# A change to a kernel

A Trainium2 kernel in raw Bass. Each change is traced through the code before it is run; then its result is given, and at the end why.

## The inputs

From the reference program:

~~~python
D_MODEL = 1024
BATCH = 1
SEQ = 512
DEPTH = 2
HEAD_DIM = 64
BLOCK = 128
A_Q_HEADS = 8
A_KV_HEADS = 2
A_WINDOW = 128
B_Q_HEADS = 8
B_KV_HEADS = 2
CMP_LEN = 32
CMP_STRIDE = 16
CMP_HIDDEN = 128
SLC_LEN = 64
N_SLC = 16
N_LOCAL_SLC = 2
B_WINDOW = 512
D_FF = 2816
CONV_WIDTH = 3
ROPE_THETA = 10000.0
EPS = 1e-6
TINY = 1e-30
A_WIDTH = A_Q_HEADS * HEAD_DIM
A_KV_WIDTH = A_KV_HEADS * HEAD_DIM
B_WIDTH = B_Q_HEADS * HEAD_DIM
B_KV_WIDTH = B_KV_HEADS * HEAD_DIM
N_NSA_GATES = 3 * B_Q_HEADS
IN_SIZES = (A_WIDTH, A_KV_WIDTH, A_KV_WIDTH,
            B_WIDTH, B_KV_WIDTH, B_KV_WIDTH, B_KV_WIDTH, B_KV_WIDTH, B_KV_WIDTH, B_KV_WIDTH,
            N_NSA_GATES, D_MODEL, D_MODEL)
IN_COLS = sum(IN_SIZES)
N_A_LAYERS = DEPTH // 2
N_B_LAYERS = DEPTH - N_A_LAYERS
DN_HEADS = 8
DN_HEAD_DIM = D_MODEL // DN_HEADS
DN_WIDTH = DN_HEADS * DN_HEAD_DIM
CONV_K = 4
DN_CHUNK = 64
DA_HEADS = 8
DA_HEAD_DIM = D_MODEL // (2 * DA_HEADS)
DA_V_DIM = 2 * DA_HEAD_DIM
Q_BLOCK = 128
def setup_inputs(seed=0):
    out = dict(first_inputs(seed))
    for name, value in second_inputs(seed + 1).items():
        if name != "x":
            out[name + "_2"] = value
    return out
def setup_inputs(seed=0):
    import zlib
    import numpy as np
    out = dict(_drawn_inputs(seed))
    spreads = {}
    factors = {'cmp_b1': 3.075,
     'ffn_conv_b': 3.242,
     'a_norm_w_2': 6.255,
     'b_lambda_2': 7.12,
     'b_subln_w_2': 6.424}
    for name, (base, spread) in spreads.items():
        noise = np.random.default_rng([zlib.crc32(name.encode()), seed]).standard_normal(out[name].shape)
        drawn = base * np.exp(spread * noise) if base else spread * noise
        out[name] = __import__('jax').numpy.asarray(drawn.astype(out[name].dtype))
    for name, factor in factors.items():
        out[name] = (out[name] * factor).astype(out[name].dtype)
    return out
~~~

## The kernel

This version passes the check below. Parts that the changes do not touch are left out, as marked.

~~~python
from contextlib import ExitStack, contextmanager
import math
import numpy as np
import concourse.bass as bass
from concourse import mybir
F32 = mybir.dt.float32
I32 = mybir.dt.int32
U32 = mybir.dt.uint32
F32R = mybir.dt.float32r
ALU = mybir.AluOpType
ACT = mybir.ActivationFunctionType
AX = mybir.AxisListType.X
P = 128
T = 512
NT = T // P
D = 1024
KD = D // P
LAYERS = 2
HD = 64
R = 8
HIGHS = 2
# ... lines 22 to 29 left out
SCALE = HD ** -0.5
# ... lines 31 to 34 left out
PAD = FIRST_SLOTS - LAYERS * sum(S_LAYER)
# ... lines 36 to 69 left out
class Sequence:
    def __init__(self, eng, settled, old, new, *channels):
        self.eng, self.settled, self.old, self.new = eng, settled, old, new
# ... lines 73 to 79 left out
    def step(self, mark=None, ch=None, inc=1):
        ch = ch or self.chief
        self.n[ch] = self.n.get(ch, 0) + inc
        if mark:
            self.new.marks[self.tag + mark] = {ch: (self.n[ch], [name for name, _ in self.loops])}
        return inc
# ... lines 86 to 88 left out
    def value(self, ch, n, loops, back=None):
# ... lines 90 to 105 left out
    def at(self, mark, of=None, back=None, first=False):
        counts = self.old.marks.get(self.tag + mark) or self.old.marks.get(mark)
        if counts is None:
            return 1
        ch = of or next(iter(counts))
        n, loops = counts[ch]
        return self.value(ch, n, [] if first else loops, back)
    def so_far(self, ch=None):
        ch = ch or self.chief
        return self.value(ch, self.n[ch], [name for name, _ in self.loops])
    def following(self, ch, plus=1):
# ... lines 117 to 135 left out
        for ch, n in self.n.items():
# ... lines 137 to 139 left out
    def count_of(self, tile, low, high):
        self.eng.sem_inc(self.settled, 1)
        return self.eng.value_load(tile, min_val=low, max_val=high)
def build(nc, ins, out, old, new):
    ctx = ExitStack()
    with ctx:
        def sb(name, shape, dt=F32):
            return ctx.enter_context(nc.sbuf_tensor(name, shape, dt))
        def semaphore(name):
            return ctx.enter_context(nc.semaphore(name))
        pe_done, act_done, dve_done, pool_done = (semaphore(n) for n in ("pe_done", "act_done", "dve_done", "pool_done"))
        slot_used = semaphore("slot_used")
        weights_cast, weights_split = semaphore("weights_cast"), semaphore("weights_split")
        settled = semaphore("settled")
        const_in, positions_in, gains_in, small_in, result_out = (
            semaphore(n) for n in ("const_in", "positions_in", "gains_in", "small_in", "result_out"))
        x_in = [semaphore(f"x_in{k}") for k in range(KD)]
        rows_gathered, rows_scattered, rows_written = (
            [semaphore(f"{n}{i}") for i in range(2)] for n in ("rows_gathered", "rows_scattered", "rows_written"))
        rows_back = [semaphore(f"rows_back{t}") for t in range(NT)]
        slot_in = [semaphore(f"slot_in{r}") for r in range(R)]
        expert_in = [[semaphore(f"expert_in{m}_{p}") for p in range(SLOTS_JOB)] for m in range(2)]
        (expert_used, expert_cast, expert_split, rows_turned, rows_high, rows_low, gate_silu, hidden_made,
         hidden_turned, hidden_high, hidden_low, output_out, gather_number, scatter_number) = (
            [semaphore(f"{n}{m}") for m in range(2)]
# ... lines 165 to 167 left out
        psum = ctx.enter_context(nc.psum_tensor("psum", [P, 8, 512], F32))
        const = sb("const", [P, CC_COLS])
        def cc(name):
            return const[:, CC[name][0]:CC[name][1]]
        ident, ones, perm = cc("ident"), cc("ones"), cc("perm")
# ... lines 173 to 188 left out
        ring_r = nc.alloc_sbuf_tensor_at("ring_rounded", [P, R * D], F32R, offset=nc.sbuf_base - 4 * R * D) \
            .rearrange("p (a c) -> p a c", a=R)
        x = sb("x", [P, KD, T])
        ARENA = 37464
        arena = sb("arena", [P, ARENA])
        arena_start = nc.sbuf_base - 4 * ARENA
        def rounded(name, part):
            tiles, cols = part.shape[1:]
            twin = nc.alloc_sbuf_tensor_at(name, [P, tiles * cols], F32R, offset=arena_start + 4 * part.offset)
            return twin.rearrange("p (a c) -> p a c", a=tiles)
        used = [0]
        def take(*dims):
# ... lines 201 to 204 left out
            part = arena[:, start:start + n]
            if len(dims) > 1:
                letters = "abcd"[:len(dims)]
                part = part.rearrange(f"p ({' '.join(letters)}) -> p {' '.join(letters)}",
# ... lines 209 to 216 left out
        sq = sigb
# ... lines 218 to 226 left out
        cosT, sinT, rs = take(T), take(T), take(T)
# ... lines 228 to 246 left out
        highs = rounded("highs", arena[:, ARENA - HIGHS * D:].rearrange("p (a c) -> p a c", a=HIGHS))
# ... lines 248 to 257 left out
        def two_highs(name, part):
            both_ = rounded(name, part.rearrange("p (a b) t -> p a (b t)", b=2))
            return [both_[:, i, :] for i in range(2)]
# ... lines 261 to 284 left out
        xh = rounded("x_part0", take(KD, T))
        xl = [rounded(f"x_low{k}", (take(T) if k < 4 else z_slot(k)).unsqueeze(1))[:, 0] for k in range(KD)]
        late = arena[:, late_start:late_start + 8 * T].rearrange("p (a t) -> p a t", t=T)
        kd_b, vb_b, X_b = ([take(T), late[:, 2 * n], late[:, 2 * n + 1]] for n in range(3))
        K_b, T1_b, tg_b = ([take(T) for _ in range(n)] for n in (3, 2, 2))
        lt_b, M_b = ([take(T), late[:, 6 + n]] for n in range(2))
        K0_b, dm_b, osq_b = (take(T) for _ in range(3))
# ... lines 292 to 295 left out
        zo_high = [rounded(f"zo_high{g}", q_of(g).unsqueeze(1))[:, 0] for g in range(DH)]
        zo_low = [rounded(f"zo_low{g}", z_of(g).unsqueeze(1))[:, 0] for g in range(DH)]
# ... lines 298 to 306 left out
        assert used[0] <= ARENA - HIGHS * D
        used[0] = 0
        sq3 = take(KD, T)
        kda = take(KD, T)
        vda = take(NT, D)
        qda = take(KD, T)
        oda = take(KD, T)
        osq = take(KD, T)
        xlow3 = take(KD, T)
        pda = take(6, T)
        ptd = take(2, T)
        rs3 = take(T)
# ... lines 319 to 326 stand in the diff
        sq4 = ehigh[:, 0:4].rearrange("p a (b t) -> p (a b) t", t=T)
        htm = ehigh[:, 4:8]
        yt = ehigh[:, 8:12]
        y2 = ew[:, 0:8].rearrange("p (a b) c -> p a b c", b=2)
        rs4 = ew[:, 8, 0:T]
        lg = take(NT, 36)
        rt_all = take(6 * NT, 32)
        rt = [rt_all[:, NT * i:NT * i + NT] for i in range(6)]
        rc = take(24, NT)
# ... lines 336 to 351 left out
        ew_r, ehigh_r = ([rounded(f"{name}_r{p}", part[:, p:p + 1])[:, 0] for p in range(SLOTS_JOB)]
                         for name, part in (("ew", ew), ("ehigh", ehigh)))
        xT_high_r, xT_low_r, hT_high_r, hT_low_r = (rounded(n, v) for n, v in (
# ... lines 355 to 360 left out
        CHAIN = [(j, kind, qt, [k for k in (qt - 1, qt) if k >= 0] if kind == "A" else list(range(qt + 1)))
                 for j in range(4) for qt in range(NT) for kind in ("A", "cmp", "slc", "win")]
        NP = len(CHAIN)
        KEYS = {"A": 0, "slc": 1, "win": 2}
        def bank_of_tile(r):
            return r if r < 5 else (r - 5) % 4
        def bank_before(r):
            return r - 5 if r < 9 else r - 4
        LAST_PAIR_LAST = (0, 1, 2, 4, 5, 6, 3, 7)
# ... lines 370 to 382 stand in the diff
            _, kind, _, kts = CHAIN[p]
            return NC if kind == "cmp" else P * len(kts)
        @blk.sync
        def _(sp):
            seq = Sequence(sp, settled, old, new, "dma_const", "dma_pos", "dma_gains", "dma_x", "dma_out", "dma_small")
            apart = SM["gains"][1]
            sp.dma_start(small[:, 0:apart], ins["small"][0][:, 0:apart]).then_inc(gains_in, 16)
            for k in range(KD):
                sp.dma_start(x[:, k, :], ins["xT"][:, k, :]).then_inc(x_in[k], 16)
# ... lines 392 to 399 left out
            for r in range(4, R):
# ... lines 401 to 403 left out
            def used(turn, r):
                sp.wait_ge(slot_used, turn * R + (r + 1))
            def fill(i0, i1):
                with sp.Fori(i0, i1) as i:
                    for r in range(R):
                        used(i, r)
                        sp.dma_start(ring[:, r, :], wstream[bass.ds(i * R + r, 1)]
                                     .rearrange("o p n -> (o p) n")).then_inc(slot_in[r], 16)
            def fill_experts(m):
# ... lines 413 to 423 left out
                first = expert(0)
# ... lines 425 to 456 left out
        def _(pool):
            seq = Sequence(pool, settled, old, new, "pool", "dma_g0", "dma_g1", "dma_y0", "dma_y1")
            pool.sem_inc(pool_done, seq.step(inc=16))
# ... lines 460 to 512 left out
            def at(table):
                return bass.IndirectOffsetOnAxis(ap=table, axis=0)
            for m in ("m0", "m1"):
                pool.wait_ge(dve_done, seq.at(f"{m}.start"))
                pool.sem_inc(settled, 1)
# ... lines 518 to 524 left out
                pool.wait_ge(slot_used, seq.at(f"{m}.ex.begin.pe", of="slot"))
# ... lines 526 to 530 left out
                def number(dst, table, job, numbered):
                    pool.sem_inc(settled, 1)
                    pool.tensor_copy(dst.bitcast(I32), table[:, bass.ds(job, 1)].bitcast(I32)).then_inc(numbered, 1)
                    pool.wait_ge(numbered, job + 1)
                    pool.sem_inc(settled, 1)
# ... lines 536 to 541 left out
                def scatter(job):
                    number(sidx, idx, job, scatter_number[mi])
                    pool.wait_ge(output_out[mi], job + 2)
                    pool.sem_inc(settled, 1)
# ... lines 546 to 565 left out
        def _(pe):
            seq = Sequence(pe, settled, old, new, "pe", "slot", "split_pe")
            pe.sem_inc(pe_done, seq.step(inc=64))
            pe.sem_inc(slot_used, seq.step(ch="slot", inc=R))
# ... lines 570 to 575 left out
            def slot():
# ... lines 577 to 579 left out
            def weights():
                c = seq.n["slot"]
                pe.wait_ge(weights_split, seq.following("split_pe"))
                seq.step(ch="split_pe")
                return highs[:, c % HIGHS, :], ring_r[:, c % R, :]
            def product(acc, lhs, rhs, start, stop):
                pe.matmul(acc, lhs[0], rhs[0], start=start, stop=False)
                pe.matmul(acc, lhs[0], rhs[1], start=False, stop=False)
                return pe.matmul(acc, lhs[1], rhs[0], start=False, stop=stop)
            def tile(stage, r, src, drained=act_done, first=None):
                if r >= 4:
                    pe.wait_ge(drained, seq.at(f"{stage}.d{r - 4}"))
                w = [v.rearrange("p (k c) -> p k c", c=P) for v in weights()]
                for k in range(KD):
                    if r == 0 and first:
                        pe.wait_ge(dve_done, seq.at(f"{first}.lo{k}"))
                    mm = product(psum[:, r % 4, :], [v[:, k, :] for v in w],
                                 [v[:, k, :] for v in src], k == 0, k == KD - 1)
                mm.then_inc(slot_used, seq.step(f"{stage}.t{r}", ch="slot"))
# ... lines 599 to 638 left out
            def idle_products(n, bank):
                for _ in range(n):
                    pe.matmul(psum[:, bank, :], ones, const[:, 0:512], start=True, stop=True)
# ... lines 642 to 676 left out
            for l in range(LAYERS):
              with seq.layer(l):
# ... lines 679 to 744 left out
                def turn(p):
                    _, kind, qt, kts = CHAIN[p]
# ... lines 747 to 757 left out
                def weigh(p):
                    j, kind, qt, kts = CHAIN[p]
                    cols_out = slice(0, P) if kind == "A" else slice(P, 2 * P)
                    first, last = kind in ("A", "cmp"), kind in ("A", "win")
# ... lines 762 to 997 left out
            for r in range(8):
# ... lines 999 to 1005 left out
                for k in range(KD):
                    if r == 0:
                        pe.wait_ge(dve_done, seq.at(f"zo.lo{k}"))
                    mm = product(psum[:, WO_BANK[r % 4], :], [v[:, k, :] for v in w], [zo_high[k], zo_low[k]],
                                 k == 0, k == KD - 1)
                mm.then_inc(slot_used, seq.step(f"wo.t{r}", ch="slot"))
            layer_norm_sums("l0", sq2, total2, (7, 1))
            def experts(m, xsrc):
# ... lines 1014 to 1016 left out
                for k in range(KD):
# ... lines 1018 to 1022 left out
                    if k == 3:
                        pe.matmul(psum[:, 5, NT:NT + 36], ones, bias_rows[:, int(m[1]), :], start=True, stop=True)
                        pe.wait_ge(act_done, seq.at(f"{stage}.rs"))
# ... lines 1026 to 1147 left out
            pe.sem_inc(settled, 1)
# ... lines 1149 to 1152 left out
            def scores2(u):
                hd_, qt = u // 4, u % 4
                if qt == 0:
                    pe.wait_ge(act_done, seq.at(f"qk.d{2 * hd_ + 1}"))
                if u >= 2:
                    pe.wait_ge(act_done, seq.at(f"a{u - 2}.e"))
                for s_ in range(2):
                    dims = slice(HD * s_, HD * s_ + HD)
                    pe.matmul(psum[:, 2 * (u % 2) + s_, 0:(qt + 1) * P], qda[dims, hd_, qt * P:(qt + 1) * P],
                              kda[dims, hd_, 0:(qt + 1) * P], start=True, stop=True) \
                        .then_inc(pe_done, seq.step(f"a{u}.S"))
            for r in range(2 * FIRST_HEADS):
# ... lines 1165 to 1172 left out
                w = [v.rearrange("p (k c) -> p k c", c=P) for v in weights()]
                for k in range(KD):
                    mm = product(psum[:, bank_of[r], :], [v[:, k, :] for v in w], [v[:, k, :] for v in x_parts],
                                 k == 0, k == KD - 1)
                mm.then_inc(slot_used, seq.step(f"qk.t{r}", ch="slot"))
            fill_weights = []
            def fill_step(i):
                n, k = i // KD, i % KD
                if k == 0:
                    pe.wait_ge(act_done, seq.at(f"qk.d{2 * FIRST_HEADS + n - 2}"))
                    fill_weights[:] = [v.rearrange("p (k c) -> p k c", c=P) for v in weights()]
                mm = product(psum[:, (5, 7)[n % 2], :], [v[:, k, :] for v in fill_weights],
                             [v[:, k, :] for v in x_parts], k == 0, k == KD - 1)
                if k == KD - 1:
                    mm.then_inc(slot_used, seq.step(f"qk.t{2 * FIRST_HEADS + n}", ch="slot"))
            def turn2(u):
                pe.wait_ge(dve_done, seq.at(f"a{u}.p"))
                if u:
                    pe.wait_ge(act_done, seq.at(f"a{u - 1}.t"))
                for i in range(u % 4 + 1):
                    mm = pe.transpose(psum[:, 4, i * P:(i + 1) * P], pda[:, 2 * (u % 3), i * P:(i + 1) * P], ident)
                mm.then_inc(pe_done, seq.step(f"a{u}.T"))
            def weigh2(u):
# ... lines 1196 to 1211 stand in the diff
                    scores2(u + 2)
                steps = list(range(done, done + FILL[u]))
                done += FILL[u]
# ... lines 1215 to 1232 stand in the diff
        def _(act):
            seq = Sequence(act, settled, old, new, "act", "dma_h0", "dma_h1", "dma_b0", "dma_b1", "dma_b2", "dma_b3", "cast", "stream_act")
            seq.step(ch="stream_act", inc=R)
            act.sem_inc(act_done, seq.step(inc=64))
            for mi in range(2):
                act.sem_inc(output_out[mi], 1)
            def meet(stage):
                seq.note(f"{stage}.begin.act")
                act.wait_ge(act_done, seq.so_far())
                act.wait_ge(pe_done, seq.at(f"{stage}.begin.pe"))
                act.wait_ge(slot_used, seq.at(f"{stage}.begin.pe", of="slot"))
                act.wait_ge(dve_done, seq.at(f"{stage}.begin.dve"))
            def cast_weights(passed_over=0):
                r, value = seq.arrival("stream_act")
                act.wait_ge(slot_in[r], value)
                act.wait_ge(slot_used, seq.following("stream_act", -1 - passed_over))
                act.activation(highs[:, r % HIGHS, :], ring[:, r, :], ACT.Copy) \
                    .then_inc(weights_cast, seq.step(ch="cast"))
                seq.step(ch="stream_act")
            def high(stage, k, dst, src):
                act.wait_ge(dve_done, seq.at(f"{stage}.h{k}"))
                act.activation(dst[:, k, :], src[:, k, :], ACT.Copy) \
                    .then_inc(act_done, seq.step(f"{stage}.hi{k}"))
            def highs_of(stage, dst, src):
                for k in range(KD):
                    act.activation(dst[:, k, :], src[:, k, :], ACT.Copy) \
                        .then_inc(act_done, seq.step(f"{stage}.hi{k}"))
            def logs_and_exponentials():
                act.preload_act_table_set("natural_log_exp_and_others")
            def first_weights(high):
                for dst in high:
                    r, value = seq.arrival("stream_act")
                    act.wait_ge(slot_in[r], value)
                    act.activation(dst, ring[:, r, :], ACT.Copy) \
                        .then_inc(weights_cast, seq.step(ch="cast"))
                    seq.step(ch="stream_act")
            def highs_and_squares(stage, arrived, gain):
                for k in range(KD):
                    arrived(k)
                    act.activation(oab8_r[:, k, :], x[:, k, :], ACT.Copy, scale=gain[:, k:k + 1]) \
                        .then_inc(act_done, seq.step(f"{stage}.hi{k}"))
                    act.activation(sq[:, k, :], x[:, k, :], ACT.Square).then_inc(act_done, seq.step(f"{stage}.sq{k}"))
            def rstd(stage, div=D, eps="eps", bank=7):
                act.wait_ge(pe_done, seq.at(f"{stage}.ss"))
                act.activation(rs, psum[:, bank, :], ACT.Ln, bias=cc(eps), scale=1.0 / div) \
                    .then_inc(act_done, seq.step(f"{stage}.ln"))
                act.wait_ge(act_done, seq.so_far())
                act.activation(rs, rs, ACT.Exp, scale=-0.5).then_inc(act_done, seq.step(f"{stage}.rs"))
# ... lines 1281 to 1283 left out
            for l in range(LAYERS):
              with seq.layer(l):
# ... lines 1286 to 1301 left out
                for r in range(2, NFM):
# ... lines 1303 to 1308 left out
                    if r == 3:
                        act.wait_ge(pe_done, seq.at("n1.cols"))
                        act.activation(token_rs, psum[:, 7, 0:NT], ACT.Copy).then_inc(act_done, seq.step())
# ... lines 1312 to 1319 left out
                for kv in range(2):
                    act.wait_ge(slot_used, seq.at(f"cmp.u{kv}"))
                    act.activation(hid[:, kv, :], psum[:, 1 + kv, 0:2 * NC], ACT.Gelu_apprx_tanh,
                                        bias=sm("b1")[:, kv:kv + 1]).then_inc(act_done, seq.step(f"cmp.hid{kv}"))
# ... lines 1324 to 1332 left out
                def exps(p):
                    j, kind, _, _ = CHAIN[p]
# ... lines 1335 to 1337 left out
                    for g in range(2):
# ... lines 1339 to 1342 left out
                        act.activation(pbuf[:, u, 0:width(p)], psum[:, u, 0:width(p)], ACT.Exp, bias=c[:, 1, :],
                                       scale=SCALE, accum_out=c[:, 2, :]).then_inc(act_done, seq.step(f"h{p}.e"))
                def evict(p):
# ... lines 1346 to 1353 left out
                    act.activation(dst, src, ACT.Copy).then_inc(act_done, seq.step(f"h{p}.t"))
                def heads_out(q):
                    j, _, qt, _ = CHAIN[4 * q + 3]
# ... lines 1357 to 1362 left out
                act.wait_ge(slot_used, seq.at("tm.s3"))
                for t in (3, 0, 1, 2):
                    act.activation(values[:, :, t, :], psum[:, 4 + t, 0:3 * P].rearrange("p (b c) -> p b c", b=3), ACT.Copy,
                                   scale=token_rs[:, t:t + 1]).then_inc(act_done, seq.step())
                    act.activation(gate[:, t, :], psum[:, 4 + t, GATE_C:TM_COLS], ACT.Exp, scale=minus_token_rs[:, t:t + 1]) \
                        .then_inc(act_done, seq.step(f"tm.e{t}"))
                for p in range(0, NP, 2):
# ... lines 1370 to 1377 left out
                    if p % 4 == 2:
                        n = p // 4
                        act.wait_ge(slot_used, seq.at(f"gates.t{n}"))
# ... lines 1381 to 1385 left out
                for k in LAST_PAIR_LAST:
# ... lines 1387 to 1391 left out
                    act.activation(oab8_r[:, k, :], outs[:, k // 4, k % 4, :], ACT.Copy) \
                        .then_inc(act_done, seq.step(f"oab.hi{k}"))
# ... lines 1394 to 1405 left out
                for r in range(8):
                    act.wait_ge(slot_used, seq.at(f"out.t{r}"))
                    act.activation(oab8[:, r, :], psum[:, r % 4, :], ACT.Square) \
                        .then_inc(act_done, seq.step(f"n2.sq{r}"))
                    if r == 0:
                        logs_and_exponentials()
                    act.activation(y[:, r, :], psum[:, r % 4, :], ACT.Copy).then_inc(act_done, seq.step(f"out.d{r}"))
# ... lines 1413 to 1416 left out
                    if r == 6:
                        first_weights(up_high[2:4])
                        cast_weights(4)
                rstd("n2")
                cast_weights(4)
# ... lines 1422 to 1427 left out
                def high_g(k):
                    act.wait_ge(dve_done, seq.at(f"up.f{k}"))
                    act.activation(g_high(k), g_ff[:, k, :], ACT.Copy) \
                        .then_inc(act_done, seq.step(f"down.hi{k}"))
                for r in range(2, 2 * PAIRS):
                    if r == 3 or r >= 5:
                        cast_weights()
# ... lines 1435 to 1439 left out
                act.wait_ge(slot_used, seq.at(f"up.t{2 * PAIRS - 1}"))
                for k in range(PAIRS):
                    if k + HIGHS < PAIRS:
                        cast_weights()
                    for n in LATE_HIGHS[k]:
                        if n >= EARLY + 8:
                            act.wait_ge(slot_used, seq.at(f"down.t{n - EARLY - 8}"))
                        high_g(n)
                    if k == PAIRS - HIGHS - 2:
                        logs_and_exponentials()
                passed = PAD if l == LAYERS - 1 else 0
                seq.step(ch="stream_act", inc=passed)
                first_weights(next_high)
                if l + 1 < LAYERS:
                    cast_weights(4)
                for c in (7, 0, 1, 2, 3, 4, 5, 6):
                    if c == 6:
                        act.wait_ge(slot_used, seq.at(f"down.t{PAIRS - 1}"))
                    else:
# ... lines 1459 to 1468 stand in the diff
            def layer_norm(stage, which, sq_, rs_, banks=(7, 6)):
                for k in range(KD):
                    act.wait_ge(dve_done, seq.at(f"{stage}.c{k}"))
                    act.activation(sq_[:, k, :], x[:, k, :], ACT.Square) \
                        .then_inc(act_done, seq.step(f"{stage}.sq{k}"))
                act.wait_ge(pe_done, seq.at(f"{stage}.ss"))
                act.activation(rs_, psum[:, banks[1], :], ACT.Ln, bias=cc("lneps"), scale=1.0 / D) \
                    .then_inc(act_done, seq.step())
                act.wait_ge(act_done, seq.so_far())
                act.activation(rs_, rs_, ACT.Exp, scale=-0.5).then_inc(act_done, seq.step(f"{stage}.rs"))
                for k in range(KD):
                    if k == 4 and stage in ROUTED:
                        act.wait_ge(pe_done, seq.at(f"{ROUTED[stage]}.rc"))
                        act.activation(s2("ab")[:, 0:NT + 36], psum[:, 5, 0:NT + 36], ACT.Copy)                             .then_inc(act_done, seq.step(f"{stage}.rc"))
                    act.wait_ge(dve_done, seq.at(f"{stage}.n{k}"))
                    act.activation(x[:, k, :], x[:, k, :], ACT.Identity, bias=norm_rows[:, 2 * which + 1, k:k + 1],
                                   scale=norm_rows[:, 2 * which, k:k + 1]).then_inc(act_done, seq.step(f"{stage}.x{k}"))
# ... lines 1486 to 1489 left out
            for k in range(KD):
                act.wait_ge(dve_done, seq.at(f"L{LAYERS - 1}.n4.x{k}"))
                act.activation(xh[:, k, :], x[:, k, :], ACT.Copy).then_inc(act_done, seq.step(f"xdn.hi{k}"))
            def decay_terms():
# ... lines 1494 to 1499 left out
                act.activation(sc[:, 3, 0:8], s2("alog"), ACT.Exp).then_inc(act_done, seq.step())
                act.wait_ge(dve_done, seq.at("ab.abs"))
                act.activation(sc[:, 2, :], sc[:, 1, :], ACT.Exp, scale=-1.0).then_inc(act_done, seq.step())
                act.wait_ge(act_done, seq.so_far())
                act.activation(sc[:, 2, :], sc[:, 2, :], ACT.Ln, bias=cc("one")).then_inc(act_done, seq.step("ab.sp"))
            act.wait_ge(dve_done, seq.at("dn.zeros"))
            def dn_out(n):
                act.wait_ge(slot_used, seq.at(f"dn.t{n}"))
                if n >= 24:
                    act.activation(z_of(n - 24), psum[:, DN_BANK[n], :], ACT.Copy).then_inc(act_done, seq.step(f"dn.d{n}"))
# ... lines 1510 to 1524 left out
            def norm_square(m):
# ... lines 1526 to 1528 left out
                act.activation(norm_sq[m % 4], (q_of, k_of)[m % 2](m // 2), ACT.Square) \
                    .then_inc(act_done, seq.step(f"nq{m}.sq"))
            def norm_scale(which):
                logs_and_exponentials()
                for m in which:
                    act.wait_ge(pe_done, seq.at(f"nq{m}.ss"))
                    act.activation(norm_sq[m % 4], psum[:, norm_bank(m), :], ACT.Ln, bias=cc("eps")) \
                        .then_inc(act_done, seq.step(f"nq{m}.ln"))
                act.wait_ge(act_done, seq.so_far())
                for m in which:
                    act.activation(norm_sq[m % 4], norm_sq[m % 4], ACT.Exp, scale=-0.5) \
                        .then_inc(act_done, seq.step(f"nq{m}.rs"))
            for n in range(24):
# ... lines 1542 to 1548 left out
                if n >= 6 and n % 6 < 2:
                    first = 4 * (n // 6 - 1) + 2 * (n % 6)
                    norm_square(first)
                    norm_square(first + 1)
                if n == 6:
                    act.wait_ge(pe_done, seq.at("ab.gc"))
                    act.activation(bg[:, GC, :], psum[:, 5, 0:32], ACT.Copy).then_inc(act_done, seq.step("ab.gcc"))
                    act.activation(bg[:, EL, :], psum[:, 5, 32:64], ACT.Exp).then_inc(act_done, seq.step("ab.el"))
                    act.activation(sc[:, 4, :], psum[:, 5, 0:32], ACT.Exp).then_inc(act_done, seq.step("ab.egc"))
                    act.wait_ge(dve_done, seq.at("ab.dif"))
                    act.activation(bg[:, EKD, :], sc[:, 5, :], ACT.Exp).then_inc(act_done, seq.step("ab.ekd"))
            def row_exp(g):
# ... lines 1561 to 1563 left out
                act.activation(eg_b, psum[:, 6, :], ACT.Exp).then_inc(act_done, seq.step(f"d{g}.egb"))
            def decay(g):
                act.wait_ge(dve_done, seq.at(f"d{g}.masked"))
                act.activation(dm_b, dm_b, ACT.Exp).then_inc(act_done, seq.step(f"d{g}.dec"))
            def level_out(g, lev):
# ... lines 1569 to 1571 left out
                act.activation(T1_b[lev % 2], psum[:, 0, :], ACT.Copy).then_inc(act_done, seq.step(f"d{g}.Ts{lev}"))
            def new_values(g, t):
# ... lines 1574 to 1576 left out
                act.activation(vn_b, psum[:, 3, 0:P], ACT.Copy).then_inc(act_done, seq.step(f"d{g}.vn{t}"))
            def out_square(g):
                act.wait_ge(pe_done, seq.at(f"d{g}.o{NT - 1}"))
                act.activation(osq_b, psum[:, 4 + g % 2, :], ACT.Square).then_inc(act_done, seq.step(f"d{g}.osq"))
            def out_log(g):
# ... lines 1582 to 1584 left out
                act.activation(osq_b, psum[:, 1, :], ACT.Ln, bias=cc("eps"), scale=1.0 / P) \
                    .then_inc(act_done, seq.step(f"d{g}.ln"))
            def out_scale(g):
                act.wait_ge(act_done, seq.at(f"d{g}.ln"))
                act.activation(osq_b, osq_b, ACT.Exp, scale=-0.5).then_inc(act_done, seq.step(f"d{g}.ors"))
            def zo_hi(g):
                act.wait_ge(dve_done, seq.at(f"d{g}.z"))
                act.activation(zo_high[g], z_of(g), ACT.Copy).then_inc(act_done, seq.step(f"zo.hi{g}"))
# ... lines 1593 to 1645 left out
            def experts(m, which):
# ... lines 1647 to 1661 left out
                act.activation(rc[:, 9, :], rc[:, 8, :], ACT.Exp).then_inc(act_done, seq.step(f"{m}.e2"))
# ... lines 1663 to 1667 left out
                def cast(p, landed):
                    act.wait_ge(expert_in[mi][p], landed)
                    act.activation(ehigh_r[p], ew[:, p, :], ACT.Copy).then_inc(expert_cast[mi], 1)
                def rows_out(job):
                    act.wait_ge(rows_turned[mi], job + 1)
                    act.activation(xT_high_r.rearrange("p k c -> p (k c)"), psum[:, 0:2, :].rearrange("p b c -> p (b c)"),
                                   ACT.Copy).then_inc(rows_high[mi], 1)
# ... lines 1675 to 1713 left out
                for t in range(NT):
                    act.wait_ge(dve_done, seq.at(f"{m}.yt{t}"))
                    act.activation(sq4[:, 0:2, :].rearrange("p a t -> p (a t)"), yt[:, t, :], ACT.Copy,
# ... lines 1717 to 1720 left out
                layer_norm(m, which, sq4, rs4, (7, 1))
            experts("m0", 1)
            act.sem_inc(settled, 1)
            for half in range(2):
                for _ in range(4):
                    cast_weights()
                act.wait_ge(slot_used, seq.at(f"vda{half}.s3"))
                for t in range(NT):
                    act.activation(vda[:, t, 512 * half:512 * half + 512], psum[:, 4 * half + t, :], ACT.Copy) \
# ... lines 1730 to 1732 left out
            def qk_out(r):
                bank = bank_of[r] if r < 2 * FIRST_HEADS else (5, 7)[r % 2]
                dst, hd_ = QK_TILES[r]
                act.wait_ge(slot_used, seq.at(f"qk.t{r}"))
                act.activation(dst[:, hd_, :], psum[:, bank, :], ACT.Copy).then_inc(act_done, seq.step(f"qk.d{r}"))
                cast_weights()
# ... lines 1739 to 1741 left out
            act.wait_ge(dve_done, seq.at("lam.s"))
            act.activation(lam[:, 132:134], lam[:, 130:132], ACT.Exp).then_inc(act_done, seq.step("lam.e"))
            def exps2(u):
# ... lines 1745 to 1747 left out
                    act.wait_ge(pe_done, seq.at(f"a{u - 3}.T"))
                c = dcols[:, u % 4, :]
                for s_ in range(2):
                    act.activation(pda[:, 2 * (u % 3) + s_, 0:w], psum[:, 2 * (u % 2) + s_, 0:w], ACT.Exp,
                                   bias=c[:, 2 + s_:3 + s_], scale=SCALE, accum_out=c[:, 4 + s_:5 + s_]) \
                        .then_inc(act_done, seq.step(f"a{u}.e"))
            def head_out(hd_):
                act.wait_ge(pe_done, seq.at(f"a{4 * hd_ + 3}.o"))
# ... lines 1756 to 1766 stand in the diff
            for u in range(NU):
                if 1 < u + 1 < NU:
                    exps2(u + 1)
                w = (u % 4 + 1) * P
                act.wait_ge(pe_done, seq.at(f"a{u}.T"))
                if u >= 2:
                    act.wait_ge(pe_done, seq.at(f"a{u - 2}.o"))
# ... lines 1774 to 1793 stand in the diff
        def _(dve):
            seq = Sequence(dve, settled, old, new, "dve", "split", "stream_dve")
            seq.step(ch="stream_dve", inc=R)
            dve.sem_inc(dve_done, seq.step(inc=64))
            def split_weights(n, of=None):
                for i in range(n):
                    c = seq.n["stream_dve"]
                    high = highs[:, c % HIGHS, :] if of is None else of[i]
                    dve.wait_ge(weights_cast, seq.following("split"))
                    dve.tensor_tensor(ring_r[:, c % R, :], ring[:, c % R, :], high.bitcast(F32), ALU.subtract).then_inc(weights_split, seq.step(ch="split"))
                    seq.step(ch="stream_dve")
            def meet(stage):
# ... lines 1806 to 1808 left out
                dve.wait_ge(slot_used, seq.at(f"{stage}.begin.pe", of="slot"))
                dve.wait_ge(act_done, seq.at(f"{stage}.begin.act"))
            def low(stage, k, dst, src, hi):
                dve.wait_ge(act_done, seq.at(f"{stage}.hi{k}"))
                dve.tensor_tensor(dst[:, k, :], src[:, k, :], hi[:, k, :].bitcast(F32), ALU.subtract) \
                    .then_inc(dve_done, seq.step(f"{stage}.lo{k}"))
            def low_of(stage, k, gain):
                dve.wait_ge(act_done, seq.at(f"{stage}.hi{k}"))
                dve.scalar_tensor_tensor(h_r[:, k, :], x[:, k, :], gain[:, k:k + 1], oab8_r[:, k, :].bitcast(F32),
                                         ALU.mult, ALU.subtract).then_inc(dve_done, seq.step(f"{stage}.lo{k}"))
            def residual_and_lows(stage, dst, src, gain, low_k):
                dve.wait_ge(act_done, seq.at(f"{stage}.rs"))
                for k in range(KD + 2):
                    if k < KD:
                        dve.scalar_tensor_tensor(dst[:, k, :], src(k), gain[:, k:k + 1], rs, ALU.mult, ALU.mult) \
# ... lines 1824 to 1830 left out
            def sum_of_squares(stage, src, order=range(KD), which=None):
                for n, k in enumerate(order):
                    if which is not None and n not in which:
                        continue
                    dve.wait_ge(act_done, seq.at(f"{stage}.sq{k}"))
# ... lines 1836 to 1841 left out
            def add_up(acc, src, k, first=0):
                if k == first + 1:
                    dve.tensor_tensor(acc, src(first), src(k), ALU.add).then_inc(dve_done, seq.step())
# ... lines 1845 to 1847 left out
            def make_angles():
# ... lines 1849 to 1853 left out
                dve.tensor_scalar(ang, pf, cc("invf"), None, ALU.mult).then_inc(dve_done, seq.step())
# ... lines 1855 to 1859 left out
                dve.tensor_scalar(turns, turns, MAGIC, None, ALU.subtract).then_inc(dve_done, seq.step())
# ... lines 1861 to 1883 left out
            for l in range(LAYERS):
              with seq.layer(l):
# ... lines 1886 to 1914 left out
                dve.wait_ge(act_done, seq.at("n1.rs"))
                for r in range(NFM):
                    dve.wait_ge(slot_used, seq.at(f"fm.t{r}"))
# ... lines 1918 to 1935 left out
                def maxima(p):
                    j, kind, qt, _ = CHAIN[p]
# ... lines 1938 to 1962 left out
                def normalise(p):
                    j, kind, qt, _ = CHAIN[p]
# ... lines 1965 to 2048 left out
                for r in range(2 * PAIRS):
                    pair, half = r // 2, r % 2
# ... lines 2051 to 2077 left out
                passed = PAD if l == LAYERS - 1 else 0
# ... lines 2079 to 2129 left out
            def step(*args, mark=None, op=None):
                op(*args).then_inc(dve_done, seq.step(mark))
                dve.wait_ge(dve_done, seq.so_far())
# ... lines 2133 to 2316 left out
            def add_mix(stage, r, ps):
                dve.scalar_tensor_tensor(x[:, r, :], x[:, r, :], ALPHA, ps, ALU.mult, ALU.add) \
                    .then_inc(dve_done, seq.step(f"{stage}.r{r}"))
# ... lines 2320 to 2340 left out
            def experts(m):
# ... lines 2342 to 2445 left out
                def split(p, value):
                    dve.wait_ge(expert_cast[mi], value)
                    TT(ew_r[p], ew[:, p, :], ehigh_r[p].bitcast(F32), ALU.subtract).then_inc(expert_split[mi], 1)
                def rows_rest(job):
                    dve.wait_ge(rows_high[mi], job + 1)
                    TT(xT_low_r.rearrange("p k c -> p (k c)"), psum[:, 0:2, :].rearrange("p b c -> p (b c)"),
                       xT_high_r.rearrange("p k c -> p (k c)").bitcast(F32), ALU.subtract).then_inc(rows_low[mi], 1)
# ... lines 2453 to 2455 left out
                def hidden_rest(job):
                    dve.wait_ge(hidden_high[mi], job + 1)
                    TT(hT_low_r.rearrange("p f c -> p (f c)"), psum[:, 6, :],
                       hT_high_r.rearrange("p f c -> p (f c)").bitcast(F32), ALU.subtract).then_inc(hidden_low[mi], 1)
# ... lines 2460 to 2494 left out
                if m == "m0":
                    split_weights(2)
# ... lines 2497 to 2499 left out
            lp = s2("lam").rearrange("p (a b d) -> p a b d", a=2, b=2)
            step(lam[:, 0:128].rearrange("p (a d) -> p a d", a=2), lp[:, :, 0, :], lp[:, :, 1, :], ALU.mult,
                 op=dve.tensor_tensor)
            dve.tensor_reduce(lam[:, 130:132], lam[:, 0:128].rearrange("p (a d) -> p a d", a=2), AX, ALU.add) \
                .then_inc(dve_done, seq.step("lam.s"))
            split_weights(7 + 2 * FIRST_HEADS)
            dve.wait_ge(act_done, seq.at("lam.e"))
            step(lam[:, 134:135], lam[:, 133:134], lam[:, 132:133], ALU.subtract, op=dve.tensor_tensor)
            step(lam[:, 134:135], lam[:, 134:135], -LAM_INIT, None, ALU.add, op=dve.tensor_scalar)
            step(lam[:, 135:136], s2("subln"), 1.0 - LAM_INIT, None, ALU.mult, op=dve.tensor_scalar)
            def maxima2(u):
# ... lines 2511 to 2514 left out
                dve.tensor_tensor(banks[:, :, w - P:w], banks[:, :, w - P:w], rows(cc("causal"), 2), ALU.add) \
# ... lines 2516 to 2521 left out
            def combine(u):
                w = (u % 4 + 1) * P
                dve.wait_ge(act_done, seq.at(f"a{u}.e"))
                c = dcols[:, u % 4, :]
                p0, p1 = pda[:, 2 * (u % 3), 0:w], pda[:, 2 * (u % 3) + 1, 0:w]
                dve.reciprocal(c[:, 6:8], c[:, 4:6]).then_inc(dve_done, seq.step())
                dve.wait_ge(dve_done, seq.so_far())
                dve.tensor_tensor(c[:, 8:9], c[:, 7:8], lam[:, 134:135], ALU.mult) \
                    .then_inc(dve_done, seq.step())
                dve.tensor_scalar(p0, p0, c[:, 6:7], None, ALU.mult).then_inc(dve_done, seq.step())
# ... lines 2532 to 2537 stand in the diff
            for u in range(NU):
                if 1 < u + 1 < NU:
# ... lines 2540 to 2556 stand in the diff
                if r < KD - 1:
                    add_up(total3, lambda k: x[:, k, :], r)
                    seq.note("l1.acc")
            layer_norm("l1", rs3)
            experts("m1")
def constants():
    c = np.zeros((P, CC_COLS), np.float32)
    def put(name, a):
        c[:, CC[name][0]:CC[name][1]] = a
    i = np.arange(P)
    put("ident", np.eye(P))
    put("ones", np.ones((P, P)))
# ... lines 2569 to 2591 left out
    put("eps", EPS)
# ... lines 2593 to 2613 left out
def lay_out(a):
# ... lines 2615 to 2624 left out
        slots.append(by_token(np.concatenate([va, vsb, vwb, gn], axis=1)))
# ... lines 2626 to 2628 left out
        slots.append(np.concatenate([ba, bb], axis=2))
# ... lines 2630 to 2667 left out
    ln = np.stack([a[n][l] for l in range(LAYERS) for n in ("ln_mix_g_2", "ln_mix_b_2", "ln_ffn_g_2", "ln_ffn_b_2")])
# ... lines 2669 to 2691 left out
    for _ in range(3):
# ... lines 2693 to 2702 left out
~~~

## The check

Each version is built for the chip and then run in the instruction-level simulator with its race detector on. The run must end, and the outputs must be finite and agree with the reference within bounds. A version can fail by a data race, a semaphore race, a deadlock, NaN or inf, wrong values, a read of memory that it has not written, or a refusal by the build. The simulator fills memory that was never written with NaN and refuses most reads of bytes that still belong to an earlier tile.

## Change 1, to the kernel above

~~~diff
--- before.py
+++ after.py
@@ -319,8 +319,11 @@
         total3 = pda[:, 0]
         lam = take(160)
         dcols = take(4, 16)
-        sq3_r, oda_r, kda_r, xlow3_r = (rounded(n, v) for n, v in (
-            ("sq3_r", sq3), ("oda_r", oda), ("kda_r", kda), ("xlow3_r", xlow3)))
+        sq3_r, xlow3_r = (rounded(n, v) for n, v in (
+            ("sq3_r", sq3), ("xlow3_r", xlow3)))
+        kda_r, oda_r = ([rounded(f"{name}_r{k}", part[:, k:k + 1])[:, 0] for k in range(KD)]
+                        for name, part in (("kda", kda), ("oda", oda)))
+        wo2_high = two_highs("wo2_high", sq3[:, 0:4])
         used[0] = 0
         ew = take(SLOTS_JOB, D)
         ehigh = take(SLOTS_JOB, D)
@@ -370,13 +373,14 @@
         NU = 8 * NT
         FIRST_HEADS = 3
         QK_TILES = [(dst, hd) for hd in range(8) for dst in (kda, qda)]
-        FILL = [4 if u < 8 else 3 for u in range(24)] + [0] * 8
+        FILL = [4 if u % 5 == 0 and u < 25 else 3 if u < 25 else 0 for u in range(32)]
         FILL_DONE = {}
         for _u in range(NU):
             for _i in range(sum(FILL[:_u]), sum(FILL[:_u + 1])):
                 if _i % KD == KD - 1:
                     FILL_DONE.setdefault(_u, []).append(_i // KD)
-        SUMS = [(0, 0), (1, 1), (2, 5), (3, 7), (4, 2), (5, 3), (6, 4), (7, 6)]
+        WO2_BANK = [5, 7, 0, 1, 2, 3, 5, 4]
+        WO2_EARLY = {u: [(0, u - 25), (1, u - 25)] for u in range(25, 31)}
         TURNS = [(QA + j, fm[:, QA + j]) for j in range(4)] + [(KA, keys_r[:, 0])] \
             + [(QB + j, turned_q[:, j]) for j in range(4)] + [(KS, keys_r[:, 1]), (KW, keys_r[:, 2])]
         def width(p):
@@ -1196,16 +1200,29 @@
                 hd_, qt = u // 4, u % 4
                 pe.wait_ge(act_done, seq.at(f"a{u}.t"))
                 if qt == 0 and hd_:
-                    pe.wait_ge(act_done, seq.at(f"dan.in{hd_ - 1}"))
+                    pe.wait_ge(act_done, seq.at(f"dan.ln{hd_ - 1}"))
                 for i in range(qt + 1):
                     mm = pe.matmul(psum[:, 6, qt * P:(qt + 1) * P], vda[:, i, hd_ * P:(hd_ + 1) * P],
                                    ptd[:, u % 2, i * P:(i + 1) * P], start=(i == 0), stop=(i == qt))
                 mm.then_inc(pe_done, seq.step(f"a{u}.o"))
-            def sums_of(which):
-                for hd_, bank in which:
-                    pe.wait_ge(act_done, seq.at(f"dan.sq{hd_}"))
-                    pe.matmul(psum[:, bank, :], ones, osq[:, hd_, :], start=True, stop=True) \
-                        .then_inc(pe_done, seq.step(f"dan.ss{hd_}"))
+            def head_sum(hd_):
+                pe.wait_ge(act_done, seq.at(f"dan.in{hd_}"))
+                pe.matmul(psum[:, 6, :], ones, osq[:, hd_, :], start=True, stop=True) \
+                    .then_inc(pe_done, seq.step(f"dan.ss{hd_}"))
+            wo2_weights = []
+            def wo2_begin(high):
+                c = seq.n["slot"] + len(wo2_weights)
+                for i in range(2):
+                    seq.step(ch="split_pe")
+                pe.wait_ge(weights_split, seq.so_far("split_pe"))
+                for i in range(2):
+                    pair = (highs[:, (c + i) % HIGHS, :] if high is None else high[i], ring_r[:, (c + i) % R, :])
+                    wo2_weights.append([v.rearrange("p (k c) -> p k c", c=P) for v in pair])
+            def wo2_step(r, k):
+                pe.wait_ge(dve_done, seq.at(f"oo.lo{k}"))
+                pe.sem_inc(settled, 1)
+                return product(psum[:, WO2_BANK[r], :], [v[:, k, :] for v in wo2_weights[r]],
+                               [kda_r[k], oda_r[k]], k == 0, k == KD - 1)
             done = 0
             for u in range(NU):
                 if u + 2 < NU:
@@ -1215,18 +1232,32 @@
                 for i in steps[:-1]:
                     fill_step(i)
                 turn2(u)
+                if u % 4 == 1 and u > 4:
+                    head_sum(u // 4 - 1)
                 for i in steps[-1:]:
                     fill_step(i)
                 if u:
                     weigh2(u - 1)
-            sums_of(SUMS[:4])
             weigh2(NU - 1)
-            sums_of(SUMS[4:])
-            pe.wait_ge(act_done, seq.at("dan.rs0"))
-            idle_products(6, 4)
+            head_sum(7)
+            wo2_begin(None)
+            wo2_begin(wo2_high)
+            for k in range(8):
+                for r in range(4):
+                    mm = wo2_step(r, k)
+                    if k == KD - 1:
+                        mm.then_inc(slot_used, seq.step(f"wo2.t{r}", ch="slot"))
             pe.sem_inc(settled, 1)
-            for r in range(8):
-                tile("wo2", r, (kda_r, oda_r), drained=dve_done, first="oo")
+            for r in range(4, 8):
+                if r == 4:
+                    pe.wait_ge(act_done, seq.at(f"a{NU - 1}.e"))
+                if r == 6:
+                    pe.wait_ge(dve_done, seq.at("wo2.d0"))
+                w = [v.rearrange("p (k c) -> p k c", c=P) for v in weights()]
+                for k in range(KD):
+                    mm = product(psum[:, WO2_BANK[r], :], [v[:, k, :] for v in w],
+                                 [kda_r[k], oda_r[k]], k == 0, k == KD - 1)
+                mm.then_inc(slot_used, seq.step(f"wo2.t{r}", ch="slot"))
             layer_norm_sums("l1", sq3, total3)
             experts("m1", x)
         @blk.scalar
@@ -1459,10 +1490,10 @@
                         act.wait_ge(pe_done, seq.at(f"down.c{c}"))
                     act.activation(sq[:, c, :], psum[:, c, :], ACT.Square) \
                         .then_inc(act_done, seq.step(f"n4.sq{c}"))
+                if l + 1 == LAYERS:
+                    cast_weights(4 + passed)
                 rstd("n4")
                 cast_weights(4 + passed)
-                if l + 1 == LAYERS:
-                    cast_weights(4 + passed)
             def da_high(k):
                 act.wait_ge(act_done, seq.at(f"m0.x{k}"))
                 act.activation(sq3_r[:, k, :], x[:, k, :], ACT.Copy).then_inc(act_done, seq.step(f"xda.hi{k}"))
@@ -1756,11 +1787,17 @@
                 act.activation(oda[:, hd_, :], psum[:, 6, :], ACT.Copy).then_inc(act_done, seq.step())
                 act.activation(osq[:, hd_, :], psum[:, 6, :], ACT.Square).then_inc(act_done, seq.step(f"dan.sq{hd_}"))
                 seq.note(f"dan.in{hd_}")
-            def logs_of(which):
-                for hd_, bank in which:
-                    act.wait_ge(pe_done, seq.at(f"dan.ss{hd_}"))
-                    act.activation(osq[:, hd_, :], psum[:, bank, :], ACT.Ln, bias=cc("eps"), scale=1.0 / P) \
-                        .then_inc(act_done, seq.step())
+            def head_log(hd_):
+                act.wait_ge(pe_done, seq.at(f"dan.ss{hd_}"))
+                act.activation(osq[:, hd_, :], psum[:, 6, :], ACT.Ln, bias=cc("eps"), scale=1.0 / P) \
+                    .then_inc(act_done, seq.step(f"dan.ln{hd_}"))
+            def head_exp(hd_):
+                act.wait_ge(act_done, seq.at(f"dan.ln{hd_}"))
+                act.activation(osq[:, hd_, :], osq[:, hd_, :], ACT.Exp, scale=-0.5) \
+                    .then_inc(act_done, seq.step(f"dan.rs{hd_}"))
+            def head_high(hd_):
+                act.wait_ge(dve_done, seq.at(f"dan.o{hd_}"))
+                act.activation(kda_r[hd_], oda[:, hd_, :], ACT.Copy).then_inc(act_done, seq.step(f"oo.hi{hd_}"))
             exps2(0)
             exps2(1)
             qk_out(2 * FIRST_HEADS - 1)
@@ -1774,20 +1811,25 @@
                 act.activation(ptd[:, u % 2, 0:w], psum[:, 4, 0:w], ACT.Copy).then_inc(act_done, seq.step(f"a{u}.t"))
                 if u and u % 4 == 0:
                     head_out(u // 4 - 1)
+                if u > 4 and u % 4 == 1:
+                    head_log(u // 4 - 1)
+                if u > 4 and u % 4 == 2:
+                    head_exp(u // 4 - 1)
+                if u > 8 and u % 4 == 0:
+                    head_high(u // 4 - 2)
                 for n in FILL_DONE.get(u, ()):
                     qk_out(2 * FIRST_HEADS + n)
-            logs_of(SUMS[:4])
+                if u == 25:
+                    first_weights(wo2_high)
             head_out(7)
-            logs_of(SUMS[4:])
-            act.wait_ge(act_done, seq.so_far())
-            for hd_ in range(8):
-                act.activation(osq[:, hd_, :], osq[:, hd_, :], ACT.Exp, scale=-0.5) \
-                    .then_inc(act_done, seq.step(f"dan.rs{hd_}"))
-            for k in range(KD):
-                act.wait_ge(dve_done, seq.at(f"dan.o{k}"))
-                act.activation(kda_r[:, k, :], oda[:, k, :], ACT.Copy).then_inc(act_done, seq.step(f"oo.hi{k}"))
-            for _ in range(8 - HIGHS):
-                cast_weights()
+            head_high(6)
+            head_log(7)
+            head_exp(7)
+            head_high(7)
+            cast_weights(2)
+            cast_weights(2)
+            cast_weights()
+            cast_weights()
             layer_norm("l1", 2, sq3, rs3)
             experts("m1", 3)
         @blk.vector
@@ -2532,6 +2574,14 @@
                 dve.wait_ge(dve_done, seq.so_far())
                 dve.scalar_tensor_tensor(p0, p1, c[:, 8:9], p0, ALU.mult, ALU.add) \
                     .then_inc(dve_done, seq.step(f"a{u}.p"))
+            def head_low(k):
+                dve.wait_ge(act_done, seq.at(f"oo.hi{k}"))
+                dve.tensor_tensor(oda_r[k], oda[:, k, :], kda_r[k].bitcast(F32), ALU.subtract) \
+                    .then_inc(dve_done, seq.step(f"oo.lo{k}"))
+            def head_scale(hd_):
+                dve.wait_ge(act_done, seq.at(f"dan.rs{hd_}"))
+                dve.scalar_tensor_tensor(oda[:, hd_, :], oda[:, hd_, :], lam[:, 135:136], osq[:, hd_, :],
+                                         ALU.mult, ALU.mult).then_inc(dve_done, seq.step(f"dan.o{hd_}"))
             maxima2(0)
             maxima2(1)
             split_weights(1)
@@ -2540,17 +2590,19 @@
                     maxima2(u + 1)
                 combine(u)
                 split_weights(len(FILL_DONE.get(u - 1, ())))
-            for hd_ in range(8):
-                dve.wait_ge(act_done, seq.at(f"dan.rs{hd_}"))
-                dve.scalar_tensor_tensor(oda[:, hd_, :], oda[:, hd_, :], lam[:, 135:136], osq[:, hd_, :],
-                                              ALU.mult, ALU.mult).then_inc(dve_done, seq.step(f"dan.o{hd_}"))
-            for k in range(KD):
-                low("oo", k, oda_r, oda, kda_r)
+                if u == 26:
+                    split_weights(2, of=wo2_high)
+                if u > 4 and u % 4 == 3:
+                    head_scale(u // 4 - 1)
+            for k_ in range(7):
+                head_low(k_)
+            head_scale(7)
+            head_low(7)
             for r in range(8):
                 dve.wait_ge(slot_used, seq.at(f"wo2.t{r}"))
-                add_mix("l1", r, psum[:, r % 4, :])
+                add_mix("l1", r, psum[:, WO2_BANK[r], :])
                 seq.note(f"wo2.d{r}")
-                if r < 8 - HIGHS:
+                if r < 4:
                     split_weights(1)
                 if 0 < r < KD - 1:
                     dve.wait_ge(dve_done, seq.at(f"l1.r{r}"))
~~~

### Trace

1. The hunks in order.
- Twins: `kda_r`, `oda_r` become lists of eight [P, T] F32R views. `wo2_high` is two [P, 1024] views over `sq3[:, 0:4]`.
- `FILL` is redistributed, and `WO2_BANK = [5, 7, 0, 1, 2, 3, 5, 4]` is new. `WO2_EARLY` has no printed user.
- PE: `head_sum` into bank 6 inside the loop, and `weigh2` waits for `dan.ln`. wo2 tiles 0-3 run interleaved by k, then tiles 4-7. The idle products go.
- ScalarE: one n4 cast moves before `rstd`. `head_log`, `head_exp`, `head_high` and `first_weights(wo2_high)` go inside the loop, with a new tail.
- VectorE: `head_scale` in the loop, split of two at u=26, `head_low` after it, new banks, `r < 4` splits.

2. `FILL`: 4 at u=0,5,10,15,20 and 3 at the other twenty gives 80 = 10 tiles × 8. Could a score come before its keys? Tile n=9 ends at index 79, u=24. `scores2(28)` is issued at u=26 and needs `qk.d15`, which ScalarE makes in step 24. For hd=3, `scores2(12)` at u=10 needs n=1, done at u=4. Closed.

3. Fill weights: `qk_out(r)` casts tile r+2. n=8 starts at index 64 (u=20). Its cast comes from `qk_out(12)` (n=6, index 55, u=17) and its split in VectorE step 18. n=9 starts in u=22, cast in 19, split in 20. n=2 starts in u=5, cast in 2, split in 3. No cycle.

4. Bank 6. Does `head_sum(0)` at PE u=5 destroy head 0's output? It waits `dan.in0`, noted after the Copy and the Square of bank 6 in ScalarE step 4. `weigh2(4)` comes later in PE step 5 and waits `dan.ln0`, made by `head_log(0)` in ScalarE step 5. That step needs only a5.T and a3.o, both issued earlier. The last head goes `weigh2(31)`, `head_sum(7)`, `head_log(7)`. Order closes.

5. `wo2_high` overlays the rounded x. ScalarE writes it in step 25. Its step 24 ran `qk_out(15)`, whose `act.wait_ge(slot_used, seq.at(f"qk.t{r}"))` covers the last fill product. The split at u=26 waits `weights_cast`. The later squares into `sq3` wait for `l1.c`, after all of wo2. Closed.

6. Weight counts. wo2 tiles 0 and 1 are cast by `qk_out(14)` and `qk_out(15)`, 2 and 3 by `first_weights`, 4 to 7 by the tail: eight. Splits: two in the loop, two at u=26, four under `r < 4`: eight. Tile 4 takes the high slot of tile 0; with passed_over 2 the offset is -3, two slots earlier than the default, as it should be. Tile 5 follows tile 1 likewise, and tiles 6 and 7 follow 4 and 5 with the default. PE's two `wo2_begin` calls step the split count four times and use slots c to c+3. PE r=6 waits `wo2.d0`, which needs only tile 0. No deadlock.

7. Banks of wo2. 5 and 7 were drained by `qk.d14` and `qk.d15`, before `dan.in7`. 0 and 1 held scores 30, also read before it. 2 and 3 are guarded by `a31.e`, bank 4 by `a31.t` inside `weigh2(31)`, the second use of 5 by `wo2.d0`. No pair of engines meets in a bank.

8. The n4 cast: order of casts is unchanged, and the ScalarE loop before it already waited `down.t{PAIRS - 1}`. Where PE releases the PAD slots is left out, so the `slot_in` wait cannot be fully checked.

9. Head by head on ScalarE. `head_out` runs at u=4,8,...,28 (heads 0-6). `head_log` at u=5,...,29 (0-6). `head_exp` at u=6,...,30 (0-6). `head_scale` on VectorE at u=7,...,31 (0-6). All heads are covered, with 7 in the tail.

10. `if u > 8 and u % 4 == 0: head_high(u // 4 - 2)`. First trip: u=8 fails 8 > 8. Then u=12 gives 1, 16 gives 2, 20 gives 3, 24 gives 4, 28 gives 5. The tail adds `head_high(6)` and `head_high(7)`. Who calls `head_high(0)`? Nobody: u=8 would have been head 0. The removed `for k in range(KD)` loop did cover it.

11. Follow it. `oo.hi0` is never marked. `head_low(0)` calls `seq.at("oo.hi0")`, and `if counts is None: return 1` makes the wait `act_done >= 1`, met since `seq.step(inc=64)`. So nothing hangs. VectorE then reads `kda_r[0]`, whose bytes are `kda[:, 0]`: head 0's key from `qk_out`, written as F32. They are written bytes, so neither NaN nor an ordering gap; VectorE has waited on later ScalarE marks. Its own `dan.o0` from step 7 is covered by the `dve.wait_ge(dve_done, seq.so_far())` in `combine(31)`.

12. Size of the damage. The low part is oda - K, and PE forms wh·K + wh·(oda - K) + wl·K. High and low still sum to about oda, so the gross value survives. But the "low" is now full-sized: the dropped term wl·(oda - K) is no longer second order, the low is rounded at full magnitude, and the F32R product reads K from bytes never rounded. Head 0's share of the product falls to single-product F32R accuracy. That feeds `l1` and then the expert choice of `m1`, where a small shift can change a selection. The Trainium skill does not say how an F32R matmul treats an operand never written as F32R.

13. Other heads: `head_high(1)` at u=12 overwrites `kda[:, 1]`, last read by scores 7, before `exps2(7)`. `head_high(5)` at u=28 follows scores 23. Fine.

14. Weighing. Slots, banks and waits close, apart from the unseen PAD release. The one certain fault is the missing high part of head 0, on every schedule. Its wait degenerates to 1, so it would show as inaccurate values, or as a refusal if unrounded F32R bytes are checked. The partial cancellation leaves a real chance of staying inside the bounds. The forecast is wrong values.

Verdict before the run: it gives wrong values (chance of passing: 32 in 100).

### Result

The version read memory that it had not written, or went out of bounds.

~~~text
RuntimeError: Attempt to read data for sbuf tensor kda_r0_87 (id: 50) accessed memory that's potentially conflicting with
  - arena (line 147, 
~~~

## Trying a fix

Step 10 found this fault: `u > 8` leaves head 0 without `head_high`. The refused `kda_r0_87` is `kda_r[0]`, whose bytes still belong to `arena` (line 147) through `kda`. The message is cut. A repair must write that twin after `dan.o0`; no other head is skipped.

~~~diff
--- before.py
+++ after.py
@@ -1816,5 +1816,5 @@
                 if u > 4 and u % 4 == 2:
                     head_exp(u // 4 - 1)
-                if u > 8 and u % 4 == 0:
+                if u > 4 and u % 4 == 0:
                     head_high(u // 4 - 2)
                 for n in FILL_DONE.get(u, ()):
~~~

ScalarE now runs `head_high(0)` at u=8, which writes `kda_r[0]` and marks `oo.hi0`, so `head_low(0)` waits for it. The new wait needs `dan.o0` from VectorE step 7, whose inputs ScalarE made by step 6, so no cycle forms. Key 0 was last read by scores 3. The refusal may have hidden a fault in the left-out weight stream or in the loads of the `m1` experts, which keeps some doubt. Chance of passing: 77 in 100.

The patched version passed the check.

The run confirms that giving head 0 its rounded copy removes the refusal, and that no other fault was behind it for this check; the patched version was not run on a chip. The patch cures the fault and adds only the missing copy and its mark. It gives up none of the overlap. A call of `head_high(0)` beside `head_high(6)` in the tail should also serve, though later; that variant was not run.

## Why change 1 failed

The rule is the check's own: most reads of bytes that still belong to another tile are refused, and a twin over `arena` counts as another tile. Before the change, the loop `for k in range(KD)` copied every head before its low part was formed.

A chip would be harmed too: head 0's key would serve as the high part. The size of that error was not measured.

The trace in hindsight. Steps 10 and 11 reached the missing call, the unmarked `oo.hi0` and the wait of 1. Step 11 then stopped short. Its sentence "They are written bytes, so neither NaN nor an ordering gap" holds for the bytes, but the step took it for granted that the check lets bytes written under another name be read. In the printed code, `rounded` makes each twin a separate tensor through `alloc_sbuf_tensor_at` over `arena`, and `qk_out` writes `dst[:, hd_, :]`, an `arena` view. Asking who wrote the twin under its own name gives nobody, and so the refusal.

Step 12 weighed accuracy that the run never reached, and step 14 carried that into its forecast of wrong values and considered only an unrounded-operand refusal beside it.

Step 4 is also too short: ScalarE's step 5 runs `exps2(6)` first, and `head_log(0)` waits for `dan.ss0` as well. Its conclusion stands, since PE issues `head_sum(0)` before `weigh2(4)`.

To carry over. When a loop over heads is spread across a pipeline under conditions such as `u > 8 and u % 4 == 0`, list every index it calls, and for a missing one ask whether its aliased twin was ever written under that name. In this kernel a missing mark gives a wait of 1, and on a semaphore raised at the start, as `act_done` is by `seq.step(inc=64)`, not a hang.
